# A change to a kernel

A Trainium2 kernel in Tile. Each change is traced through the code before it is run; then its result is given, and at the end why.

## The inputs

From the reference program:

~~~python
D_MODEL = 1024
BATCH = 1
SEQ = 256
DEPTH = 1
DEC_BATCH = 1
DEC_SEQ = 2048
PAST_LEN = 128
EPS = 1e-6
CHUNK = 64
GLA_HEADS = 4
GLA_DK = 32
GLA_DV = 64
GLA_RANK = 16
GLA_GATE_NORM = 16.0
GLA_QK = GLA_HEADS * GLA_DK
GLA_V = GLA_HEADS * GLA_DV
GLA_COLS = 2 * GLA_QK + 2 * GLA_V + 2 * GLA_RANK
RWKV_HEADS = 4
RWKV_HD = 64
RWKV_W = RWKV_HEADS * RWKV_HD
RWKV_W_RANK = 64
RWKV_A_RANK = 64
RWKV_G_RANK = 128
RWKV_LN_EPS = 64e-5
RWKV_COLS = 3 * RWKV_W + 2 * RWKV_W_RANK + 2 * RWKV_A_RANK + RWKV_G_RANK
SSD_HEADS = 8
SSD_HD = 64
SSD_INNER = SSD_HEADS * SSD_HD
SSD_STATE = 128
SSD_GROUPS = 2
SSD_CONV = 5
SSD_CONV_CH = SSD_INNER + 2 * SSD_GROUPS * SSD_STATE
SSD_COLS = SSD_INNER + SSD_CONV_CH + 2 * SSD_HEADS
D_MIX = GLA_V + RWKV_W + SSD_INNER
D_IN = GLA_COLS + RWKV_COLS + SSD_COLS
D_FF = -(-8 * D_MODEL // (3 * 256)) * 256
kernel_name = 'hybrid_gla_rwkv7_ssd_bidir_encoder'
~~~

The reference program's inputs, by name, type and shape:

~~~text
x_prompt: float32 [1, 256, 1024]
x_sample: float32 [1, 2048, 1024]
norm_mix: float32 [1, 1024]
w_in: float32 [1, 1024, 3504]
w_out: float32 [1, 1024, 1024]
gla_a_up: float32 [1, 2, 16, 128]
gla_a_bias: float32 [1, 2, 128]
gla_norm: float32 [1, 64]
rwkv_mu: float32 [1, 1152]
rwkv_w0: float32 [1, 2, 256]
rwkv_w_up: float32 [1, 2, 64, 256]
rwkv_a0: float32 [1, 2, 256]
rwkv_a_up: float32 [1, 2, 64, 256]
rwkv_g_up: float32 [1, 128, 256]
rwkv_k_k: float32 [1, 256]
rwkv_k_a: float32 [1, 256]
rwkv_r_k: float32 [1, 256]
rwkv_ln_g: float32 [1, 256]
rwkv_ln_b: float32 [1, 256]
ssd_conv_w: float32 [1, 5, 1024]
ssd_conv_b: float32 [1, 1024]
ssd_dt_bias: float32 [1, 2, 8]
ssd_A_log: float32 [1, 2, 8]
ssd_D: float32 [1, 8]
ssd_norm: float32 [1, 512]
norm_ffn: float32 [1, 1024]
ffn_gate: float32 [1, 1024, 2816]
ffn_up: float32 [1, 1024, 2816]
ffn_down: float32 [1, 2816, 1024]
final_norm: float32 [1024]
~~~

## The kernel

This version passes the check below. Parts that the changes do not touch are left out, as marked.

~~~python
from contextlib import ExitStack
import numpy as np
import concourse.bass as bass
import concourse.tile as tile
from concourse import mybir
F32 = mybir.dt.float32
F32R = mybir.dt.float32r
BF16 = mybir.dt.bfloat16
I8 = mybir.dt.int8
I32 = mybir.dt.int32
AF = mybir.ActivationFunctionType
ALU = mybir.AluOpType
PSUM = bass.MemoryType.PSUM
DRAM = bass.MemoryType.DRAM
P = 128
D = 1024
KD = D // P
DFF = 2816
FT = DFF // P
TB = 256
GS = 512
EPS = 1e-6
EM05 = float(np.exp(-0.5))
G_Q, G_K, G_V, G_G, G_A = 0, 128, 256, 512, 768
R0 = 800
S_Z, S_X, S_DT = 1952, 2464, 3488
def constants():
# ... lines 28 to 40 left out
    i64 = np.tile(np.eye(64, dtype=np.float32), (2, 1))
# ... lines 42 to 48 left out
    for b in (1, 2, 4, 8, 16, 32):
        low = (j // (2 * b) == t // (2 * b)) & ((j // b) % 2 == 1) & ((t // b) % 2 == 0)
        for n, x in ((f"w{b}f", low.T), (f"w{b}b", low)):
            ci.append(np.tile(x, (2, 1)).astype(np.float32))
# ... lines 53 to 57 left out
CF, CF_AT, CI, CI_AT = constants()
class Encoder:
    def __init__(self, ctx, tc, ins, y_prompt, y_sample):
# ... lines 61 to 66 left out
        pool = lambda n, b, **k: ctx.enter_context(tc.tile_pool(name=n, bufs=b, **k))
# ... lines 68 to 77 left out
    def tt(self, out, a, b, op, eng=None):
        (eng or self.nc.vector).tensor_tensor(out=out, in0=a, in1=b, op=op)
    def ts(self, out, a, s1, s2=None, op0=ALU.mult, op1=ALU.add, eng=None):
        e = eng or self.nc.vector
        if s2 is None:
            e.tensor_scalar(out=out, in0=a, scalar1=s1, scalar2=None, op0=op0)
        else:
            e.tensor_scalar(out=out, in0=a, scalar1=s1, scalar2=s2, op0=op0, op1=op1)
    def stt(self, out, a, s, b, op0, op1, eng=None):
        (eng or self.nc.vector).scalar_tensor_tensor(out=out, in0=a, scalar=s, in1=b, op0=op0, op1=op1)
    def act(self, out, in_, f, **k):
        self.nc.scalar.activation(out=out, in_=in_, func=f, **k)
    def copy(self, out, in_, eng):
        if eng == "a":
            self.nc.scalar.activation(out=out, in_=in_, func=AF.Copy)
        elif eng == "p":
            self.nc.gpsimd.tensor_copy(out=out, in_=in_)
        else:
            self.nc.vector.tensor_copy(out=out, in_=in_)
    def mm(self, out, lhsT, rhs, start=True, stop=True, tp=None, lax=False):
        self.nc.tensor.matmul(out, lhsT=lhsT, rhs=rhs, start=start, stop=stop, tile_position=tp, skip_group_check=lax)
    SLOT = {"av0": "b9", "av1": "b9x", "acc0": "b4a", "acc1": "b4b", "acc2": "b4c", "acc3": "b4d", "gate": "b4e",
# ... lines 100 to 103 left out
    FREE = {"N": "b4d", "T": "b4a", "gsq": "b9", "sth": "b4b", "sxd": "b9x"}
    def scan(self, out, mask, x):
        self.nc.vector.tensor_tensor_scan(out=out.rearrange("p a b -> p (a b)"), data0=mask[:].rearrange("p a b -> p (a b)"),
                                          data1=x, initial=0.0, op0=ALU.mult, op1=ALU.add)
    def m(self, shape, tag, dt=F32, bufs=1):
        slot = self.FREE.get(tag) if self.free else None
        slot = slot or self.SLOT.get(tag)
        if slot:
            tag, bufs = slot, 1
        self.uid = getattr(self, "uid", 0) + 1
        return self.mp.tile(shape, dt, tag=tag, name=f"{tag}_{self.uid}", bufs=bufs)
    def ps(self, pool, tag):
        self.uid = getattr(self, "uid", 0) + 1
        return pool.tile([P, 512], F32, tag=tag, name=f"{tag}_{self.uid}")
    def dense(self, wide=True):
        self.turn = (self.turn + wide) % 3
        return self.ps(self.gps, "g") if wide and self.turn == 0 else self.ps(self.dps, "d")
    def bc(self, ap, axis, n):
        a = ap.unsqueeze(axis)
        s = list(a.shape)
        s[axis] = n
        return a.to_broadcast(s)
    def setup(self):
        nc, ins, cp = self.nc, self.ins, self.cp
        o, w = CF_AT["ident"]
        ident = cp.tile([P, w], F32, name="ident")
# ... lines 130 to 132 left out
        self.rn = cp.tile([P, self.NT // P], F32, name="rn")
        dr = lambda s, n: self.dr.tile(s, F32, name=n, tag=n)
# ... lines 135 to 145 left out
    def setup_mixers(self):
        nc, ins, cp = self.nc, self.ins, self.cp
        o = CF_AT["ident"][1]
        cf = cp.tile([P, CF.shape[1] - o], F32, name="cf")
        nc.scalar.dma_start(out=cf[:], in_=ins["cf"][:, o:])
        self.c.update({n: cf[:, a - o:a - o + w] for n, (a, w) in CF_AT.items() if a >= o})
        ci = cp.tile([P, CI.shape[1]], I8, name="ci")
        cw = self.hp.tile([P, D], F32, tag="x", name="x", bufs=2)
# ... lines 154 to 156 left out
        def col(name, ap, n, scale=None):
            t = cp.tile([P, n], F32, name=name)
            with nc.allow_non_contiguous_dma(reason="parameters by channel"):
                nc.scalar.dma_start(out=t[:], in_=ap)
            return t
        def row(name, ap, n):
            t = cp.tile([P, n], F32, name=name)
            nc.scalar.dma_start(out=t[:], in_=ap.partition_broadcast(P))
            return t
        chan = lambda n: ins[n][0].rearrange("(t p) -> p t", p=P)
        self.mu = col("mu", chan("rwkv_mu"), 9)
        self.omu = cp.tile([P, 9], F32, name="omu")
        self.ts(self.omu[:], self.mu[:], -1.0, 1.0)
        self.hmu = cp.tile([P, 9], F32, name="hmu")
# ... lines 171 to 173 left out
        self.hw0 = cp.tile([P, 4], F32, name="hw0")
        self.ts(self.hw0[:], w0[:], 0.5)
        self.ha0 = cp.tile([P, 4], F32, name="ha0")
# ... lines 177 to 179 left out
        self.oka = cp.tile([P, 2], F32, name="oka")
# ... lines 181 to 184 left out
        self.wup = cp.tile([P, 256], F32, name="wup")
        nc.scalar.dma_start(out=self.wup[:], in_=ins["rwkv_w_up"][0].rearrange("d r c -> (d r) c"))
        self.aup = cp.tile([P, 256], F32, name="aup")
        nc.scalar.dma_start(out=self.aup[:], in_=ins["rwkv_a_up"][0].rearrange("d r c -> (d r) c"))
        self.gup = cp.tile([P, 256], F32, name="gup")
        nc.scalar.dma_start(out=self.gup[:], in_=ins["rwkv_g_up"][0])
        self.gla_up = cp.tile([32, 256], F32, name="gla_up")
# ... lines 192 to 195 left out
        self.gnorm = cp.tile([P, 1], F32, name="gnorm")
        for e in range(2):
            nc.scalar.dma_start(out=self.gnorm[64 * e:64 * e + 64, :], in_=ins["gla_norm"][0].rearrange("(p o) -> p o", o=1))
        cw = cp.tile([P, 8, 5], F32, name="cw")
# ... lines 200 to 202 left out
        self.cw = cp.tile([P, 8, 5], F32, name="cwh")
        self.ts(self.cw[:], cw[:], 0.5)
        cb = col("cb", chan("ssd_conv_b"), 8)
        self.cb = cp.tile([P, 8], F32, name="cbh")
# ... lines 207 to 209 left out
        self.A = cp.tile([P, 16], F32, name="Aneg")
# ... lines 211 to 214 left out
        def const(v, name):
            t = cp.tile([P, 1], F32, name=name)
            nc.vector.memset(t[:], v)
            return t
        self.k1 = const(1.0, "k1")
        self.m64 = cp.tile([P, 4, 64], BF16, name="m64")
        nc.vector.memset(self.m64[:], 1.0)
        nc.vector.memset(self.m64[:, :, 0:1], 0.0)
        self.m128 = cp.tile([P, 2, 128], BF16, name="m128")
        nc.vector.memset(self.m128[:], 1.0)
        nc.vector.memset(self.m128[:, :, 0:1], 0.0)
    def gain(self, name):
        if getattr(self, "gained", None) != name:
            self.gained, self.g = name, self.hp.tile([P, D], F32, tag="gain", name="gain")
            self.nc.gpsimd.dma_start(out=self.g[:], in_=self.ins[name][0].partition_broadcast(P))
        return self.g[:]
    def seq(self, b):
        return (0, self.Lp) if b * TB < self.Lp else (self.Lp, self.NT)
    def xrow(self, t):
        if t < self.Lp:
            return self.ins["x_prompt"][0, t:t + P, :], self.yp[0, t:t + P, :]
        t -= self.Lp
        return self.ins["x_sample"][0, t:t + P, :], self.ys[0, t:t + P, :]
    def panel(self, srcs, kt, pool=0):
        n = sum(w for _, w in srcs)
        nc, out = self.nc, []
        for k0 in range(0, kt, 4):
            kn = min(4, kt - k0)
            hi = self.wp.tile([P, 4, 256], F32R, tag="wh", name="wh", bufs=2)
            lo = self.wp.tile([P, 4, 256], F32R, tag="wl", name="wl", bufs=2)
            for j in range(0, kn, 2):
                raw = self.wp.tile([P, 2, 256], F32, tag="wr", name="wr", bufs=4)
# ... lines 247 to 251 left out
                self.copy(hi[:, j:j + 2, :n], raw[:, :, :n], "a")
                self.tt(lo[:, j:j + 2, :n], raw[:, :, :n], hi[:, j:j + 2, :n], ALU.subtract, nc.gpsimd if j == 2 and pool else None)
            out += [(hi[:, k], lo[:, k]) for k in range(kn)]
        return out
    def inv_rms(self, x, tag):
        ss = self.hp.tile([P, 4], F32, tag="ss", name="ss", bufs=2)
        for c in range(4):
            self.square(ss, c, x[:, 256 * c:256 * c + 256])
        return self.inv_rms4(ss, tag)
    def square(self, ss, c, x):
        junk = self.hp.tile([P, 256], BF16, tag="junk", name="junk")
        self.act(junk[:], x, AF.Square, accum_out=ss[:, c:c + 1])
    def inv_rms4(self, ss, tag, y=None):
        self.tt(ss[:, 0:2], ss[:, 0:2], ss[:, 2:4], ALU.add)
        self.tt(ss[:, 0:1], ss[:, 0:1], ss[:, 1:2], ALU.add)
        return self.rsqrt(ss[:, 0:1], 1.0 / D, tag, y)
    def rsqrt(self, x, scale, tag, y=None):
        t = self.hp.tile([P, 2], F32, tag=tag, name=tag, bufs=2)
        y, t = t[:, 0:1] if y is None else y, t[:, 1:2]
        self.newton(x, x, y, t, scale, EPS)
        return y
    def newton(self, s, x, y, t, scale, eps, wide=None):
        self.ts(x, s, scale, eps)
        self.ts(y.bitcast(I32), x.bitcast(I32), -0.5, float(0x5F3759DF))
        for i in range(3):
            self.tt(t, y, y, ALU.mult)
            self.stt(t, t, -0.5, x, ALU.mult, ALU.mult)
            out = y
            if wide is not None and i == 2:
                out, t, y = wide, *(self.bc(a, 2, wide.shape[2]) for a in (t, y))
            self.stt(out, t, 1.5, y, ALU.add, ALU.mult)
    def head_rs(self, sq, pool, tag, scale, eps):
        ps = self.ps(pool, tag)
        one = self.c["blk"].rearrange("p (h n) -> p h n", n=64)[:, :, 0]
        for i in range(4):
            self.mm(ps[:, 2 * i:2 * i + 2], sq[:, i // 2, i % 2 * P:(i % 2 + 1) * P], one)
        r = self.m([P, 3, 8], "hr", bufs=2)
        x, y, t = r[:, 0], r[:, 1], r[:, 2]
        w = sq[:].rearrange("p t n -> p (t n)")
        self.newton(ps[:, 0:8], x, y, t, scale, eps, w.rearrange("p (h n) -> p h n", n=64))
        for i in range(4):
            self.mm(ps[:, i * P:(i + 1) * P], w[:, i * P:(i + 1) * P], self.c["ident"])
        return ps[:].rearrange("p (t n) -> p t n", t=2)
    def norm_T(self, src, g, hT, i, rs=None):
        h = self.hp.tile([P, D], F32, tag="x", name="x", bufs=2)
# ... lines 297 to 301 left out
        def half(q):
            ps = self.ps(self.dps, "d")
            for k in range(4):
                self.nc.tensor.transpose(ps[:, k * P:(k + 1) * P], h[:, (4 * q + k) * P:(4 * q + k + 1) * P], self.c["ident"])
            v, ks = ps[:].rearrange("p (k n) -> p k n", k=4), slice(4 * q, 4 * q + 4)
            self.copy(hT[0][:, ks, cols], v, "a")
            self.tt(hT[1][:, ks, cols], v, hT[0][:, ks, cols], ALU.subtract)
        return half
    def new_hT(self):
        return [self.hp.tile([P, KD, GS], F32R, tag=f"hT{i}", name=f"hT{i}") for i in range(2)]
    def acc3(self, ps, lhs, rhs, kt):
        for k in range(kt):
            for a, b in ((0, 0), (0, 1), (1, 0)):
                self.mm(ps, lhs(k, a), rhs(k, b), start=k == 0 and a + b == 0, stop=k == kt - 1 and a == 1)
    def evac(self, out, in_):
        self.flip += 1
        self.copy(out, in_, "a" if self.flip % 2 else "v")
    def in_chan(self, hT, t0, n, cols, dst):
        w = self.ins["w_in"][0]
        pan = self.panel([(w[:, o:o + c], c) for o, c in cols], KD, 1)
        c0 = 0
        for dram, idx, rows in dst:
            ps = self.ps(self.dps, "d")
            self.acc3(ps[:rows, :n], lambda k, a: pan[k][a][:, c0:c0 + rows], lambda k, a: hT[a][:, k, :n], KD)
            ev = self.hp.tile([P, GS], F32, tag="ev", name="ev", bufs=3)
            self.evac(ev[:rows, :n], ps[:rows, :n])
            self.nc.sync.dma_start(out=dram[:rows, idx, t0:t0 + n], in_=ev[:rows, :n])
            c0 += rows
    def tok(self, lhs, pan, i, kt, wide=True):
        ps = self.dense(wide)
        self.acc3(ps[:, :256], lambda k, a: lhs[a][:, k, i * P:(i + 1) * P], lambda k, a: pan[k][a], kt)
        return ps[:, :256]
    def in_tok(self, hT, t0, n, off, dst, d0):
        pan = self.panel([(self.ins["w_in"][0][:, off:off + 256], 256)], KD, 1)
        for i in range(n // P):
            ps = self.tok(hT, pan, i, KD, False)
            ev = self.hp.tile([P, GS], F32, tag="ev", name="ev", bufs=3)
            self.evac(ev[:, :256], ps)
            self.nc.sync.dma_start(out=dst[t0 + i * P:t0 + (i + 1) * P, d0:d0 + 256], in_=ev[:, :256])
    def normed(self, t0, n, gain, src, rs=None):
        hT = self.new_hT()
        with self.tc.high_priority(offset=3000):
            for i in range(n // P):
                half = self.norm_T(src(t0 + i * P), gain, hT, i, rs and rs[t0 + i * P])
                half(0)
                half(1)
        return hT
# ... lines 349 to 352 left out
            return
        for i in range(4):
            self.in_chan(hT, t0, n, [(R0 + 256 * i, 256)], [(self.d_rk, 2 * i, P), (self.d_rk, 2 * i + 1, P)])
            yield
        self.in_chan(hT, t0, n, [(R0 + 1024, 128), (G_A, 32), (S_DT, 16)], [(self.d_rk, 8, P), (self.d_gl, 4, 48)])
        yield
        for i in range(4):
            self.in_chan(hT, t0, n, [(S_X + 256 * i, 256)], [(self.d_xb, 2 * i, P), (self.d_xb, 2 * i + 1, P)])
            yield
        self.in_chan(hT, t0, n, [(G_Q, 256)], [(self.d_gl, 0, P), (self.d_gl, 1, P)])
        yield
        self.in_tok(hT, t0, n, G_V, self.d_v, 0)
        yield
        if part == 2:
            yield from self.in_gates(hT, t0, n)
    def in_gates(self, hT, t0, n):
        self.in_chan(hT, t0, n, [(G_G, 256)], [(self.d_gl, 2, P), (self.d_gl, 3, P)])
        yield
        for i in range(2):
            self.in_tok(hT, t0, n, S_Z + 256 * i, self.d_z, 256 * i)
            yield
    def load_halo(self, t, dram, n, b, h):
        lo, hi = self.seq(b)
        a0, a1 = max(lo, b * TB - h), min(hi, b * TB + TB + h)
        o = a0 - (b * TB - h)
        self.nc.sync.dma_start(out=t[:, :, o:o + a1 - a0], in_=dram[:, :n, a0:a1])
        if o:
            self.nc.gpsimd.memset(t[:, :, 0:o], 0.0)
        e = o + a1 - a0
        if e < TB + 2 * h:
            self.nc.gpsimd.memset(t[:, :, e:TB + 2 * h], 0.0)
    def rwkv_prep(self, b):
        nc = self.nc
        p = self.m([P, 9, 260], "b9")
        pv = p[:, :, 0:258]
        self.load_halo(pv, self.d_rk, 9, b, 1)
        x = self.m([P, 9, 256], "b9x")
        self.tt(x, pv[:, :, 0:256], pv[:, :, 2:258], ALU.add)
        pc = pv[:, :, 1:257]
        for i in range(9):
            self.act(pc[:, i], pc[:, i], AF.Identity, scale=self.omu[:, i:i + 1])
            self.stt(x[:, i], x[:, i], self.hmu[:, i:i + 1], pc[:, i], ALU.mult, ALU.add)
        r, k, v = x[:, 0:2], x[:, 2:4], x[:, 4:6]
        self.act(x[:, 6], x[:, 6], AF.Tanh)
        self.act(x[:, 8], x[:, 8], AF.Tanh, scale=0.5)
        self.ts(x[:, 8], x[:, 8], 0.5, 0.5)
        sw, sa = self.m([P, 4, 256], "b4a"), self.m([P, 4, 256], "b4b")
        for dst, up, src, bias in ((sw, self.wup, 6, self.hw0), (sa, self.aup, 7, self.ha0)):
            for d in range(2):
                ps = self.ps(self.sps, "s")
                for t in range(2):
                    self.mm(ps[:, t * 256:(t + 1) * 256], up[64 * d:64 * d + 64, t * P:(t + 1) * P], x[64 * d:64 * d + 64, src])
                for t in range(2):
                    self.act(dst[:, 2 * d + t], ps[:, t * 256:(t + 1) * 256], AF.Tanh, scale=0.5, bias=bias[:, 2 * d + t:2 * d + t + 1])
        self.ts(sw[:], sw[:], -0.5 * EM05, -0.5 * EM05)
        self.ts(sa[:], sa[:], 0.5, 0.5)
        flat = p[:].rearrange("p a b -> p (a b)")
        cs = flat[:, 0:1024].rearrange("p (a b) -> p a b", a=16)
        for i in range(4):
            self.scan(cs[:, 4 * i:4 * i + 4], self.m64, sw[:, i])
        EP, EN = self.m([P, 16, 65], "b4d"), self.m([P, 16, 65], "b4e")
        for E, s in ((EP, 1.0), (EN, -1.0)):
            nc.gpsimd.memset(E[:, :, 0:1], 1.0)
            self.act(E[:, :, 1:65], cs, AF.Exp, scale=s)
        kn, sq = self.m([P, 2, 256], "b2a"), self.m([P, 2, 256], "psq")
        for t in range(2):
            self.act(kn[:, t], k[:, t], AF.Copy, scale=self.kk[:, t:t + 1])
        self.tt(sq[:], kn[:], kn[:], ALU.mult, self.nc.gpsimd)
        self.stt(kn[:], kn[:], -1.0, self.head_rs(sq, self.sps, "s", 1.0, 1e-12), ALU.mult, ALU.mult)
        kd = sw
        for t in range(2):
            self.act(kd[:].rearrange("p (d t) n -> p t d n", d=2)[:, t], sa[:].rearrange("p (d t) n -> p t d n", d=2)[:, t],
                     AF.Identity, scale=self.ka[:, t:t + 1], bias=self.oka[:, t:t + 1])
        for d in range(2):
            self.tt(kd[:, 2 * d:2 * d + 2], kd[:, 2 * d:2 * d + 2], k, ALU.mult)
            self.stt(sa[:, 2 * d:2 * d + 2], sa[:, 2 * d:2 * d + 2], -1.0, kn[:], ALU.mult, ALU.mult)
        c4 = lambda a: a.rearrange("p t (c n) -> p (t c) n", n=64)
        for d in (1, 0):
            if d:
                q = flat[:, 0:1032], flat[:, 1032:2056]
            else:
                q = self.m([P, 1032], "AR", bufs=2), self.m([P, 1024], f"BK{b % 2}")
            AR = q[0][:, 0:1024].rearrange("p (u s n) -> p u s n", u=8, s=2)
            BK = q[1][:, 0:1024].rearrange("p (u s n) -> p u s n", u=8, s=2)
            ep, en = EP[:, 8 * d:8 * d + 8], EN[:, 8 * d:8 * d + 8]
            if d == 0:
                ea, er, eb = ep[:, :, 0:64], ep[:, :, 1:65], en[:, :, 1:65]
            else:
                ea, er, eb = en[:, :, 1:65], en[:, :, 0:64], ep[:, :, 0:64]
            self.tt(AR[:, :, 0], c4(kn[:]), ea, ALU.mult)
            self.tt(AR[:, :, 1], c4(r), er, ALU.mult)
            self.tt(BK[:, :, 0], c4(sa[:, 2 * d:2 * d + 2]), eb, ALU.mult)
            self.tt(BK[:, :, 1], c4(kd[:, 2 * d:2 * d + 2]), eb, ALU.mult)
            self.copy(q[0][:, 1024:1032].unsqueeze(2), ep[:, :, 64:65], "p")
            if d:
                nc.scalar.dma_start(out=self.q_r[b][:], in_=flat[:, 0:2056])
        return q, x, sq
    def rwkv_values(self, b, x, sq):
        nc, r, k, v = self.nc, x[:, 0:2], x[:, 2:4], x[:, 4:6]
        gO = self.m([P, 2, 2, 256], "qo")
        ps = self.ps(self.cps, "c")
        for t in range(2):
            self.mm(ps[:, t * 256:(t + 1) * 256], self.gup[:, t * P:(t + 1) * P], x[:, 8])
        self.copy(gO[:, 1], ps[:].rearrange("p (t n) -> p t n", t=2), "a")
        for t in range(2):
            self.stt(sq[:, t], r[:, t], self.rk[:, t:t + 1], k[:, t], ALU.mult, ALU.mult)
        ps = self.ps(self.cps, "c")
        for t in range(2):
            self.mm(ps[:, t * 256:(t + 1) * 256], self.c["blk"], sq[:, t])
        self.tt(gO[:, 0], ps[:].rearrange("p (t n) -> p t n", t=2), v, ALU.mult)
        nc.scalar.dma_start(out=self.q_o[b][:, 512:1536], in_=gO[:].rearrange("p a t n -> p (a t n)"))
        UV = self.m([P, 4, 4, 64], "UV")
        for i in range(2):
            ps = self.ps(self.cps, "c")
            for c in range(2):
                for t in range(2):
                    nc.tensor.transpose(ps[0:64, c * 256 + t * P:c * 256 + (t + 1) * P],
                                        v[:, t, 64 * (2 * i + c):64 * (2 * i + c) + 64], self.c["ident"])
            self.copy(UV[64:128, 2 * i:2 * i + 2], ps[0:64, :].rearrange("p (c u n) -> p c u n", c=2, u=4), "a")
        nc.scalar.dma_start(out=self.q_v[b][:], in_=UV[64:128].rearrange("p c u n -> p (c u n)"))
        return UV
    def rwkv_local(self, q, d, N, T):
        nc = self.nc
        AR = q[0][:, 0:1024].rearrange("p (t c n) -> p t c n", t=2, c=4)
        BK = q[1][:].rearrange("p (t c n) -> p t c n", t=2, c=4)
        s = "fb"[d]
        SC, W, BKt = [], [], []
        for i in range(2):
            SC.append(self.m([P, 2, 2, 2, 128], f"SC{i}"))
            W.append(self.m([P, 4, 64], f"W{i}"))
            BKt.append(self.m([P, 2, 2, 2, 64], f"BKt{i}"))
        for e in range(2):
            nc.gpsimd.memset(N[64 * e:64 * e + 64, :, :, 64 - 64 * e:128 - 64 * e], 0.0)
        msk, mn = self.c["m" + s], self.c["lt" if d == 0 else "gt"]
        order = (0, 1) if d == 0 else (1, 0)
        for i in order:
            nc.gpsimd.tensor_copy(out=W[i][:], in_=self.bc(self.c["i64"], 1, 4))
            for e in range(2):
                ps = self.ps(self.sps, "s")
                for cc in range(2):
                    for t in range(2):
                        o = (2 * cc + t) * P
                        self.mm(ps[:, o:o + P], BK[64 * e:64 * e + 64, t, 2 * i + cc], AR[64 * e:64 * e + 64, t, 2 * i + cc])
                pv = ps[:].rearrange("p (c t n) -> p c t n", c=2, t=2)
                b2 = lambda a: self.bc(self.bc(a, 1, 2), 1, 2)
                h, cs, A = slice(64 * e, 64 * e + 64), slice(2 * i, 2 * i + 2), pv[0:64, :, :, 0:64]
                nc.vector.copy_predicated(out=W[i][h].rearrange("p (c t) n -> p c t n", c=2), mask=b2(self.ci["w1" + s][h]), data=A)
                self.tt(N[h, cs, :, h], A, b2(mn[0:64, 0:64]), ALU.mult)
                self.tt(SC[i][:, :, :, e], pv, b2(msk), ALU.mult)
        for e in range(2):
            ps, h = self.ps(self.sps, "s"), slice(64 * e, 64 * e + 64)
            for c in range(4):
                for t in range(2):
                    o = (2 * c + t) * 64
                    nc.tensor.transpose(ps[:, o:o + 64], BK[h, t, c], self.c["ident"][h, h])
            pv = ps[:].rearrange("p (i c t n) -> p i c t n", i=2, c=2, t=2)
            for i in order:
                self.copy(BKt[i][:, :, :, e], pv[:, i], "a")
        N = N.rearrange("p c t n -> p (c t) n")
        X = q[1][:, 0:1024].rearrange("p (u n) -> p u n", u=8)
        nc.gpsimd.memset(X, 0.0)
        fl = lambda a: a.rearrange("p u n -> p (u n)")
        def prod(L, us, R):
            ps = self.ps(self.sps, "s")
            for i, u in enumerate(range(us.start, us.stop)):
                for e in range(2):
                    h = slice(64 * e, 64 * e + 64)
                    self.mm(ps[h, i * 64:(i + 1) * 64], L[:, u, h], R[:, i])
            return ps[:, 0:256].rearrange("p (u n) -> p u n", u=4)
        for bl in (2, 4, 8, 16, 32):
            part = lambda a, k: a.rearrange("p u (g s n) -> p u g s n", s=2, n=bl)[:, :, :, k ^ d]
            tn = []
            for i in order:
                us = slice(4 * i, 4 * i + 4)
                nc.vector.transpose(out=fl(T[:, us]), in_=fl(W[i][:]))
                tn.append(prod(N, us, T[:, us]))
            for i, ps in zip(order, tn):
                us = slice(4 * i, 4 * i + 4)
                for e in range(2):
                    h = slice(64 * e, 64 * e + 64)
                    self.copy(part(X[h, us, h], 0), part(ps[h], 0), "a")
                nc.vector.copy_predicated(out=part(W[i][:], 1), mask=part(self.bc(self.ci[f"w{bl}{s}"], 1, 4), 1),
                                          data=part(prod(X, us, W[i][:]), 1))
        return AR, SC, BKt, W
    def rwkv_chain(self, d, q, UV, loc, S, put):
        AR = loc[0]
        WT = q[0][:, 1024:1032].rearrange("p (t c) -> p t c", t=2)
        pair = lambda a: a.rearrange("p (t n) -> p t n", t=2)
        units = [(t, e, slice(64 * e, 64 * e + 64), 2 * t + e) for t in range(2) for e in range(2)]
        chunk = lambda x, c: x[c // 2][:, c % 2].rearrange("p t e n -> p (t e) n")
        for i, c in enumerate(range(4) if d == 0 else range(3, -1, -1)):
            if i % 2 == 0:
                ps = self.ps(self.cps, "c")
                Z, U, Y = pair(ps[:, 0:128]), pair(ps[:, 128:256]), pair(ps[:, 256:512])
                ZV = self.m([P, 2, 2, 64], "Z")
                V = ps[:, 256:512].rearrange("p (c t n) -> p c t n", c=2, t=2)
                for k in (0, 1):
                    j = 2 * (c // 2) + k
                    for t, e, h, u in units:
                        self.mm(V[h, k, t], chunk(loc[1], j)[64:128, u, 0:64], UV[64:128, j, u])
                self.copy(ZV[:], V, "a")
            N, Zs = Z, ZV[:, c % 2]
            SC, BKt = chunk(loc[1], c), chunk(loc[2], c)
            W = loc[3][c // 2][:, 2 * (c % 2):2 * (c % 2) + 2]
            wt = WT[:, :, c:c + 1].to_broadcast([P, 2, 64])
            o = slice(64 * (c % 2), 64 * (c % 2) + 64)
            if d == 1:
                S2 = self.m([P, 2, 64], "S", bufs=4)
                self.tt(S2[:], S, wt, ALU.mult)
                S = S2[:]
            for t, e, h, u in units:
                self.mm(Z[h, t], AR[h, t, c, 0:64], S[h, t])
            for t, e, h, u in units:
                self.mm(Y[h, t, o], S[h, t], AR[h, t, c, 64:128], start=t == 0, stop=False, lax=True)
            self.tt(Zs, Z, Zs, ALU.add)
            for t, e, h, u in units:
                self.mm(U[h, t], W[h, t], Zs[h, t], start=False, lax=True)
            UVe = UV[0:64, c].rearrange("p (t e) n -> p t e n", e=2)
            self.copy(UVe[:, :, 0], U[0:64], "a")
            self.copy(UVe[:, :, 1], U[64:128], "v")
            for t, e, h, u in units:
                self.mm(N[h, t], BKt[:, u], UV[:, c, u], start=False, lax=True)
            for t, e, h, u in units:
                self.mm(Y[h, t, o], UV[:, c, u], SC[:, u, 64:128], start=False, lax=True)
            Sn = self.m([P, 2, 64], "S", bufs=4)
            self.tt(Sn[:], N, S, ALU.add)
            if d == 0:
                self.tt(Sn[:], Sn[:], wt, ALU.mult)
            S = Sn[:]
            if i % 2:
                put(slice(128 * (c // 2), 128 * (c // 2) + 128), Y)
        return S
    def gla_a(self, b, st):
        nc, S = self.nc, st["g"]
        p = self.m([P, 5, 256], "b9")
        ga, gb = self.m([P, 2, 2, 256], "ga"), self.m([P, 2, 2, 256], "gb")
        t0 = b * TB
        nc.sync.dma_start(out=p[:, 0:2], in_=self.d_gl[:, 0:2, t0:t0 + TB])
        nc.sync.dma_start(out=p[0:48, 4], in_=self.d_gl[0:48, 4, t0:t0 + TB])
        vt = self.m([P, 2, 256], "gv")
        nc.sync.dma_start(out=vt[:], in_=self.d_v[t0:t0 + TB, :].rearrange("(c p) n -> p c n", p=P))
        ps = self.ps(self.gps, "g")
        pv = ps[:].rearrange("p (d n) -> p d n", d=2)
        for d in range(2):
            self.mm(pv[:, d], self.gla_up[:, d * P:(d + 1) * P], p[0:32, 4])
        la, ab = ga[:, 0], ga[:, 1]
        for d in range(2):
            self.ts(la[:, d], pv[:, d], self.gb[:, d:d + 1], 0.0, ALU.add, ALU.min)
            self.act(ab[:, d], pv[:, d], AF.Abs, bias=self.gb[:, d:d + 1])
        self.act(ab, ab, AF.Exp, scale=-1.0)
        self.act(ab, ab, AF.Ln, bias=self.k1[:])
        self.tt(la, la, ab, ALU.subtract)
        cs = gb[:, 0].rearrange("p d (c n) -> p (d c) n", c=2)
        for d in range(2):
            self.scan(cs[:, 2 * d:2 * d + 2], self.m128, la[:, d])
        qg = self.m([P, 902], "qg")
        sc = self.m([P, 2, 4], "gsc")
        self.act(sc[:, 0].unsqueeze(2), cs[:, :, 63:64], AF.Exp, scale=1.0 / 16)
        self.act(sc[:, 1].unsqueeze(2), cs[:, :, 127:128], AF.Exp, scale=1.0 / 16)
        lm = self.m([P, 4], "glm")
        self.tt(lm[:].unsqueeze(2), cs[:, :, 127:128], cs[:, :, 63:64], ALU.subtract)
        self.act(lm[:], lm[:], AF.Exp, scale=1.0 / 16)
        self.copy(qg[:, 896:898], sc[:, 0, 2:4], "p")
        self.copy(qg[:, 898:900], sc[:, 1, 2:4], "p")
        self.copy(qg[:, 900:902], lm[:, 2:4], "p")
        D_ = gb[:, 1].rearrange("p d (c n) -> p (d c) n", c=2)
        mid = lambda a, o: cs[:, a:a + 2, 63:64].to_broadcast([P, 2, 128])
        self.tt(D_[:, 0:2], cs[:, 0:2], mid(0, 0), ALU.subtract)
        self.tt(D_[:, 2:4], cs[:, 2:4], la[:, 1].rearrange("p (c n) -> p c n", c=2), ALU.subtract)
        self.tt(D_[:, 2:4], D_[:, 2:4], mid(2, 0), ALU.subtract)
        xp, xn = la, ab
        self.act(xp, gb[:, 1], AF.Exp, scale=1.0 / 16)
        self.act(xn, gb[:, 1], AF.Exp, scale=-1.0 / 16)
        qd, kd = gb[:, 0], gb[:, 1]
        sc_q = float(32 ** -0.5)
        self.stt(qd[:, 0], p[:, 0], sc_q, xp[:, 0], ALU.mult, ALU.mult)
        self.stt(qd[:, 1], p[:, 0], sc_q, xn[:, 1], ALU.mult, ALU.mult)
        self.tt(kd[:, 0], p[:, 1], xn[:, 0], ALU.mult)
        self.tt(kd[:, 1], p[:, 1], xp[:, 1], ALU.mult)
        self.copy(qg[:, 512:768], qd[:, 1], "p")
        og = qg[:, 0:512].rearrange("p (t n) -> p t n", t=2)
        gP = self.m([P, 6, 128], "gP")
        for c in range(2):
            yield
            cc = slice(c * P, (c + 1) * P)
            Pm, kt = gP[:, 0:4], gP[:, 4:6]
            up = self.ps(self.gps, "g")
            for d in range(2):
                nc.tensor.transpose(up[:, (d + 1) * P:(d + 2) * P], kd[:, d, cc], self.c["ident"])
            self.copy(kt, up[:, P:3 * P].rearrange("p (d n) -> p d n", d=2), "v")
            for d in range(2):
                for h in range(4):
                    self.mm(up[32 * h:32 * h + 32, d * 64:d * 64 + 64], kt[:, d, 32 * h:32 * h + 32], vt[:, c, 64 * h:64 * h + 64], tp=(0, 32 * h))
            self.copy(qg[:, 768 + 64 * c:832 + 64 * c], up[:, 64:128], "a")
            Se = self.m([P, 64], "gSe", bufs=2)
            self.ts(Se[:], S, sc[:, 1, c:c + 1], eng=nc.gpsimd)
            Sn = self.m([P, 64], "gS", bufs=3)
            self.stt(Sn[:], up[:, 0:64], lm[:, c:c + 1], Se[:], ALU.mult, ALU.add)
            pf, pb = self.ps(self.gps, "g"), self.ps(self.gps, "g")
            qx = []
            for d, pp in ((0, pf), (1, pb)):
                qx.append(ga[:, d].rearrange("p c (h n) -> p (c h) n", h=2))
                self.tt(qx[d], self.bc(qd[:, d, cc], 1, 4), self.bc(self.c["hm"], 2, 128), ALU.mult, nc.gpsimd if d else None)
                self.mm(pp[:], kd[:, d, cc], ga[:, d].rearrange("p c n -> p (c n)"))
            self.copy(Pm, pf[:].rearrange("p (h n) -> p h n", h=4), "a")
            nc.vector.copy_predicated(out=Pm, mask=self.bc(self.ci["gt"], 1, 4), data=pb[:].rearrange("p (h n) -> p h n", h=4))
            Sm = self.m([P, 64], "gSm", bufs=2)
            self.ts(Sm[:], S, sc[:, 0, c:c + 1])
            O = self.ps(self.gps, "g")
            Ov = O[:, 0:256].rearrange("p (t n) -> p t n", t=2)
            for h in range(4):
                t, e = h // 2, h % 2
# ... lines 665 to 670 left out
    def gla_b(self, b, S):
# ... lines 672 to 677 left out
        for c in (1, 0):
# ... lines 679 to 681 left out
            O = self.ps(self.aps, "a")
            Ov = O[:, 0:256].rearrange("p (t n) -> p t n", t=2)
            qx = self.m([P, 4, 128], "gqxb")
            self.tt(qx[:], self.bc(qg[:, 512 + c * P:512 + (c + 1) * P], 1, 4), self.bc(self.c["hm"], 2, 128), ALU.mult, nc.gpsimd)
            for h in range(4):
                t, e = h // 2, h % 2
                self.mm(Ov[64 * e:64 * e + 64, t], Sm[:], qx[:, h])
            self.tt(o[:, :, cc], Ov, o[:, :, cc], ALU.add)
            Se = self.m([P, 64], "gSe", bufs=2)
            self.ts(Se[:], S, qg[:, 898 + c:899 + c], eng=nc.gpsimd)
            Sn = self.m([P, 64], "gS", bufs=3)
            self.stt(Sn[:], qg[:, 768 + 64 * c:832 + 64 * c], qg[:, 896 + c:897 + c], Se[:], ALU.mult, ALU.add)
            S = Sn[:]
        sq = self.m([P, 2, 256], "gsq")
        self.tt(sq[:], o, o, ALU.mult, nc.gpsimd)
        self.stt(sq[:], o, self.gnorm[:], self.head_rs(sq, self.aps, "a", 1.0 / 64, EPS), ALU.mult, ALU.mult)
        th = self.m([P, 2, 256], "gth")
# ... lines 699 to 753 left out
    def ssd_chunk(self, b, c, cc, xc, dt, da, dd, ex, cu, S, big):
# ... lines 755 to 769 left out
        ex, cu, f, r = ex[:, c], cu[:, c], da[:, c, 0:8], da[:, c, 8:16]
        cb = self.m([P, 2, 128], "scb")
        self.copy(cb[:].rearrange("p g n -> p (g n)"), cbp[:, 256:512], "a")
        G = part(0, 1024, 8)
        for g in range(2):
            hs = slice(4 * g, 4 * g + 4)
            wp = self.ps(self.aps, "a")
            sides = []
            for i, (tri, msk, src) in enumerate((("le", "gt", f), ("ge", "lt", r))):
                rh = part(1024 + 512 * i, 512, 4)
                self.tt(rh, self.bc(self.c[tri], 1, 4), self.bc(src[:, hs], 2, 128), ALU.mult, nc.gpsimd if i else None)
                sides.append((self.c[msk], rh))
            wv = wp[:].rearrange("p (h n) -> p h n", h=4)
            for q in range(2):
                for e in range(2):
                    o, (m, rh) = slice(64 * e, 64 * e + 64), sides[e ^ q]
                    if q:
                        self.mm(wv[o, :, o], m[:, o], rh[:, :, o], start=False)
                    else:
                        self.mm(wv[o], m[:, o], rh, stop=False)
            E = part(1024 if g else 512, 512, 4)
            self.act(E, wv, AF.Exp)
            for h in range(4):
                i = 4 * g + h
                self.act(G[:, i], self.c["le"], AF.Identity, scale=dd[:, c, i:i + 1], bias=dt[:, c, 8 + i:9 + i])
            self.tt(E, E, self.bc(cb[:, g], 1, 4), ALU.mult)
            self.tt(G[:, hs], G[:, hs], E, ALU.mult)
        yd = self.ps(self.aps, "a")
        for h in range(8):
            self.mm(yd[:, h * 64:(h + 1) * 64], G[:, h], xs[:, h])
        yo = self.ps(self.aps, "a")
        for g in range(2):
            self.mm(yo[:, g * 256:(g + 1) * 256], xc[:, 6 + g, cc], S[:, 4 * g:4 * g + 4].rearrange("p h n -> p (h n)"))
        yv = qs[:, 0:512].rearrange("p (h n) -> p h n", h=8)
        self.tt(yv, yo[:].rearrange("p (h n) -> p h n", h=8), self.bc(ex[:, 0:8], 2, 64), ALU.mult)
        self.tt(qs[:, 0:512], yd[:], qs[:, 0:512], ALU.add)
        xd = self.m([P, 8, 64], "sxd")
        self.tt(xd[:], xs[:], self.bc(self.sD[:], 2, 64), ALU.mult, nc.gpsimd)
        self.tt(yv, yv, xd[:], ALU.add, nc.gpsimd)
        self.copy(qs[:, 512:520], ex[:, 8:16], "p")
        nc.scalar.dma_start(out=self.q_s[2 * b + c][:, 1040:1296].rearrange("p (g n) -> p g n", g=2), in_=xc[:, 6:8, cc])
        self.copy(qs[:, 1032:1040], ex[:, 40:48], "p")
        Sn = None
        for d in range(2):
            xu = part(1024 if d else 1536, 512, 8)
            self.tt(xu, xs[:], self.bc(cu[:, 8 * d:8 * d + 8], 2, 64), ALU.mult, nc.gpsimd)
            up = self.ps(self.aps, "a")
            for g in range(2):
                self.mm(up[:, g * 256:(g + 1) * 256], Bt[:, g], xu[:, 4 * g:4 * g + 4].rearrange("p h n -> p (h n)"))
            if d == 0:
                Sn = self.m([P, 8, 64], "sS", bufs=2)
                self.tt(Sn[:], S, self.bc(ex[:, 32:40], 2, 64), ALU.mult, nc.gpsimd)
                self.tt(Sn[:], up[:].rearrange("p (h n) -> p h n", h=8), Sn[:], ALU.add)
            else:
                self.copy(qs[:, 520:1032], up[:], "a")
        nc.scalar.dma_start(out=self.q_s[2 * b + c][:, 0:1040], in_=qs[:])
        return Sn[:]
    def ssd_b(self, b, c, S):
        nc = self.nc
        qs = self.m([P, 1040], "qsb")
        nc.sync.dma_start(out=qs[:], in_=self.q_s[2 * b + c][:, 0:1040])
        C = self.m([P, 256], "sC")
        nc.sync.dma_start(out=C[:], in_=self.q_s[2 * b + c][:, 1040:1296])
        z = self.m([P, 512], "sz")
        nc.sync.dma_start(out=z[:], in_=self.d_z[b * TB + c * P:b * TB + (c + 1) * P, :])
        th = self.m([P, 512], "sth")
        self.act(th[:], z[:], AF.Tanh, scale=0.5)
        self.stt(z[:], th[:], 1.0, z[:], ALU.add, ALU.mult)
        yo = self.ps(self.aps, "a")
        for g in range(2):
            self.mm(yo[:, g * 256:(g + 1) * 256], C[:, g * P:(g + 1) * P], S[:, 4 * g:4 * g + 4].rearrange("p h n -> p (h n)"))
        t = self.m([P, 8, 64], "sxd")
        self.tt(t[:], yo[:].rearrange("p (h n) -> p h n", h=8), self.bc(qs[:, 512:520], 2, 64), ALU.mult)
        tv = t[:].rearrange("p h n -> p (h n)")
        self.tt(tv, tv, qs[:, 0:512], ALU.add)
        self.stt(tv, tv, 0.5, z[:], ALU.mult, ALU.mult)
        ss = self.m([P, 1], "sss")
        self.act(z[:], tv, AF.Square, accum_out=ss[:])
        self.stt(tv, tv, self.rsqrt(ss[:], 1.0 / 512, "srs"), self.snorm[:], ALU.mult, ALU.mult)
        Sn = self.m([P, 8, 64], "sS", bufs=2)
        self.tt(Sn[:], S, self.bc(qs[:, 1032:1040], 2, 64), ALU.mult, nc.gpsimd)
        self.tt(Sn[:], Sn[:], qs[:, 520:1032].rearrange("p (h n) -> p h n", h=8), ALU.add, nc.gpsimd)
        return tv, Sn[:]
    def zeros(self, shape, tag):
        t = self.m(shape, tag, bufs={"S": 4, "gS": 3, "sS": 2}[tag])
        self.nc.vector.memset(t[:], 0.0)
        return t[:]
    def states(self):
        return {"r": self.zeros([P, 2, 64], "S"), "g": self.zeros([P, 64], "gS"), "s": self.zeros([P, 8, 64], "sS")}
    def pass_a(self, b, st):
        q, x, sq = self.rwkv_prep(b)
        loc = self.rwkv_local(q, 0, self.m([P, 4, 2, 128], "NF")[:], self.m([P, 8, 64], f"BK{1 - b % 2}")[:])
        UV = self.rwkv_values(b, x, sq)
        y = self.m([P, 2, 256], "qy")
        st["r"] = self.rwkv_chain(0, q, UV, loc, st["r"], lambda o, Y: self.copy(y[:, :, o], Y, "a"))
        self.nc.scalar.dma_start(out=self.q_o[b][:, 0:512], in_=y[:].rearrange("p t n -> p (t n)"))
        both = {"g": self.gla_a(b, st), "s": self.ssd_a(b, st)}
        for n in "sgggss":
            next(both[n], None)
    def pass_b(self, b, st):
        nc = self.nc
        t0 = b * TB
        self.free = t0 >= self.last
        mix = [self.m([P, KD, TB], f"mix{i}", F32R) for i in range(2)]
        def put(k0, kn, src, cols):
            self.copy(mix[0][:, k0:k0 + kn, cols], src, "a")
            self.tt(mix[1][:, k0:k0 + kn, cols], src, mix[0][:, k0:k0 + kn, cols], ALU.subtract)
        oc = slice(0, TB)
        q = self.m([P, 1032], "AR", bufs=2), self.m([P, 1024], f"BK{b % 2 if self.free else 0}")
        nc.sync.dma_start(out=q[0][:], in_=self.q_r[b][:, 0:1032])
        nc.sync.dma_start(out=q[1][:], in_=self.q_r[b][:, 1032:2056])
        UV = self.m([P, 4, 4, 64], "UV")
        nc.sync.dma_start(out=UV[64:128].rearrange("p c u n -> p (c u n)"), in_=self.q_v[b][:])
        y = self.m([P, 2, 256], "qy")[:]
        nc.sync.dma_start(out=y.rearrange("p t n -> p (t n)"), in_=self.q_o[b][:, 0:512])
        gO = self.m([P, 2, 2, 256], "qo")
        nc.sync.dma_start(out=gO[:].rearrange("p a t n -> p (a t n)"), in_=self.q_o[b][:, 512:1536])
        loc = self.rwkv_local(q, 1, self.m([P, 4, 2, 128], "N")[:], self.m([P, 8, 64], "T")[:])
        st["r"] = self.rwkv_chain(1, q, UV, loc, st["r"], lambda o, Y: self.tt(y[:, :, o], Y, y[:, :, o], ALU.add))
        ps = self.ps(self.sps, "s")
        for t in range(2):
            self.mm(ps[:, t * 256:(t + 1) * 256], self.c["blk"], y[:, t])
        p2 = lambda a: a.rearrange("p (t n) -> p t n", t=2)
        self.stt(y, p2(ps[:]), -1.0 / 64, y, ALU.mult, ALU.add)
        sq = self.m([P, 2, 256], "b2a")
        self.tt(sq[:], y, y, ALU.mult, nc.gpsimd)
        self.tt(y, y, self.head_rs(sq, self.sps, "s", 1.0 / 64, 64e-5), ALU.mult)
        for t in range(2):
            self.stt(y[:, t], y[:, t], self.lng[:, t:t + 1], gO[:, 0, t], ALU.mult, ALU.add)
            self.stt(y[:, t], y[:, t], self.lnb[:, t:t + 1], gO[:, 1, t], ALU.add, ALU.mult)
        put(2, 2, y, oc)
        og, st["g"] = self.gla_b(b, st["g"])
        put(0, 2, og, oc)
        for c in (1, 0):
            tv, st["s"] = self.ssd_b(b, c, st["s"])
            ps = self.ps(self.aps, "a")
            for i in range(4):
                nc.tensor.transpose(ps[:, i * P:(i + 1) * P], tv[:, i * P:(i + 1) * P], self.c["ident"])
            put(4, 4, ps[:].rearrange("p (k n) -> p k n", k=4), slice(c * P, (c + 1) * P))
        return mix
    def out_proj(self, b, mix):
        nc, t0 = self.nc, b * TB
        ss = [self.hp.tile([P, 4], F32, tag="so", name="so", bufs=4) for _ in range(2)]
        for c in range(4):
            cs = slice(256 * c, 256 * c + 256)
            pan = self.panel([(self.ins["w_out"][0][:, cs], 256)], KD)
            for i in range(2):
                x = self.hp.tile([P, 256], F32, tag="ev", name="xo", bufs=3)
                nc.sync.dma_start(out=x[:], in_=self.xrow(t0 + i * P)[0][:, cs])
                self.tt(x[:], self.tok(mix, pan, i, KD, t0 >= self.Lp), x[:], ALU.add)
                nc.scalar.dma_start(out=self.d_x2[t0 + i * P:t0 + (i + 1) * P, cs], in_=x[:])
                self.square(ss[i], c, x[:])
        for i in range(2):
            self.rs2[t0 + i * P] = self.inv_rms4(ss[i], "rn", self.rn[:, t0 // P + i:t0 // P + i + 1])
    def ffn(self, t0, n, after=None, inside=False):
        nc, ins = self.nc, self.ins
        nt = n // P
        rows = lambda a: a.rearrange("p (c n) -> p c n", c=4)
        g = self.gain("norm_ffn")
        hT = self.ready.pop(t0, None) or self.normed(t0, n, g, lambda t: self.d_x2[t:t + P, :], self.rs2)
        if inside:
            av = [hT[i][:, 0:4, n:] for i in range(2)]
            acc = [rows(self.hp.tile([P, D], F32, tag="x", name="x", bufs=2)[:]) for _ in range(nt)]
        else:
            acc = [rows(self.m([P, D], f"acc{i}")[:]) for i in range(nt)]
        ss = [self.hp.tile([P, 4], F32, tag="sf", name="sf", bufs=4) for _ in range(nt)]
        for i in range(nt):
            nc.sync.dma_start(out=acc[i], in_=rows(self.d_x2[t0 + i * P:t0 + (i + 1) * P, :]))
        f0 = 0
        for fn in [2] + [4] * ((FT - 2) // 4):
            if not inside:
                av = [self.m([P, 4, GS], f"av{i}", F32R) for i in range(2)]
            for f in range(0, fn, 2):
                cs = slice((f0 + f) * P, (f0 + f + 2) * P)
                if inside:
                    gate = self.hp.tile([P, 2, n], F32, tag="ev", name="gate", bufs=3)
                else:
                    gate = self.m([P, 2, GS], "gate")
                for name in ("ffn_gate", "ffn_up"):
                    pan = self.panel([(ins[name][0][:, cs], 256)], KD)
                    for j in range(2):
                        ps = self.dense(not inside)
                        self.acc3(ps[:, :n], lambda k, a: pan[k][a][:, j * P:(j + 1) * P], lambda k, a: hT[a][:, k, :n], KD)
                        if name == "ffn_gate":
                            self.act(gate[:, j, :n], ps[:, :n], AF.Tanh, scale=0.5)
                            self.stt(gate[:, j, :n], gate[:, j, :n], 1.0, ps[:, :n], ALU.add, ALU.mult)
                        else:
                            self.stt(gate[:, j, :n], ps[:, :n], 0.5, gate[:, j, :n], ALU.mult, ALU.mult)
                            self.copy(av[0][:, f + j, :n], gate[:, j, :n], "a")
                            self.tt(av[1][:, f + j, :n], gate[:, j, :n], av[0][:, f + j, :n], ALU.subtract)
            for c in range(4):
                half = None
                if f0 + fn == FT and after and c < after[1] // P:
                    with self.tc.high_priority(offset=3000):
                        t = after[0] + c * P
                        ready = self.ready.get(after[0]) or self.ready.setdefault(after[0], self.new_hT())
                        half = self.norm_T(self.d_x2[t:t + P, :], g, ready, c, self.rs2[t])
                cs = slice(256 * c, 256 * c + 256)
                pan = self.panel([(ins["ffn_down"][0][f0 * P:(f0 + fn) * P, cs], 256)], fn)
                for i in range(nt):
                    self.tt(acc[i][:, c], self.tok(av, pan, i, fn, not inside), acc[i][:, c], ALU.add)
                    if f0 + fn == FT:
                        self.square(ss[i], c, acc[i][:, c])
                    if half and i * 2 % nt == 0:
                        with self.tc.high_priority(offset=3000):
                            half(i * 2 // nt)
            f0 += fn
            if f0 < FT:
                yield
        g = self.m([P, D], "gate")
        nc.gpsimd.dma_start(out=g[:], in_=ins["final_norm"].partition_broadcast(P))
        for i in range(nt):
            self.stt(acc[i], acc[i], self.inv_rms4(ss[i], "rf"), rows(g[:]), ALU.mult, ALU.mult)
            nc.scalar.dma_start(out=rows(self.xrow(t0 + i * P)[1]), in_=acc[i])
    def run(self):
        self.setup()
        prompt = [(t, min(GS, self.Lp - t)) for t in range(0, self.Lp, GS)]
        sample = [(t, min(GS, self.NT - t)) for t in range(self.Lp, self.NT, GS)]
        done, st, sb, self.rs2, self.ready = 0, None, None, {}, {}
        def first(end):
            nonlocal done, st
            while done < self.NB:
                lo, hi = self.seq(done)
                need = (done + 1) * TB
                if need > end or (need == end and need != hi):
                    break
                if done * TB == lo:
                    st = self.states()
                self.pass_a(done, st)
                done += 1
        def second(t0, n):
            nonlocal sb
            mix = None
            for b in range((t0 + n) // TB - 1, t0 // TB - 1, -1):
                if (b + 1) * TB == self.seq(b)[1]:
                    sb = self.states()
                if mix is not None:
                    self.out_proj(b + 1, mix)
                mix = self.pass_b(b, sb)
                self.free = False
                yield
            self.out_proj(t0 // TB, mix)
        def run(*steps):
            steps = list(steps)
            while steps:
                for s, k in list(steps):
                    for _ in range(k):
                        if next(s, steps) is steps:
                            steps.remove((s, k))
                            break
        def emit(steps, k=None):
            while (k is None or k > 0) and next(steps, steps) is not steps:
                k = k and k - 1
# ... lines 1023 to 1052 left out
_INS = ["x_prompt", "x_sample", "norm_mix", "w_in", "w_out", "gla_a_up", "gla_a_bias", "gla_norm",
# ... lines 1054 to 1056 left out
def build(inputs):
# ... lines 1058 to 1060 left out
    for name in _INS + ["cf", "ci"]:
        a = np.ascontiguousarray({"cf": CF, "ci": CI}[name] if name in ("cf", "ci") else inputs[name])
        arrays[f"in_{name}"] = a
        ins[name] = nc.dram_tensor(f"in_{name}", a.shape, mybir.dt.from_np(a.dtype), kind="ExternalInput").ap()
    outs = [nc.dram_tensor(n, inputs[x].shape, F32, kind="ExternalOutput").ap()
# ... lines 1066 to 1069 left out
def kernel(**inputs):
    from concourse.bass_utils import run_bass_kernel_spmd
    nc, arrays = build(inputs)
    r = run_bass_kernel_spmd(nc, [arrays], core_ids=[0])
    return r.results[0]["y_prompt"], r.results[0]["y_sample"]
~~~

## The check

Each version is built for the chip and then run in the instruction-level simulator with its race detector on. The run must end, and the outputs must be finite and agree with the reference within bounds. A version can fail by a data race, a semaphore race, a deadlock, NaN or inf, wrong values, a read of memory that it has not written, or a refusal by the build. The simulator fills memory that was never written with NaN and refuses most reads of bytes that still belong to an earlier tile. Tile gives a tile its slot at its first write; tiles of one tag take their slots in the order in which the code first writes them, while other ready work may be reordered; a deadlock over slots is found when the kernel is built.

## Change 1, to the kernel above

~~~diff
--- before.py
+++ after.py
@@ -462,6 +462,7 @@
         self.tt(gO[:, 0], ps[:].rearrange("p (t n) -> p t n", t=2), v, ALU.mult)
         nc.scalar.dma_start(out=self.q_o[b][:, 512:1536], in_=gO[:].rearrange("p a t n -> p (a t n)"))
         UV = self.m([P, 4, 4, 64], "UV")
+        nc.gpsimd.memset(UV[0:64], 0.0)
         for i in range(2):
             ps = self.ps(self.cps, "c")
             for c in range(2):
@@ -549,7 +550,7 @@
                 for k in (0, 1):
                     j = 2 * (c // 2) + k
                     for t, e, h, u in units:
-                        self.mm(V[h, k, t], chunk(loc[1], j)[64:128, u, 0:64], UV[64:128, j, u])
+                        self.mm(V[h, k, t], chunk(loc[1], j)[:, u, 0:64], UV[:, j, u])
                 self.copy(ZV[:], V, "a")
             N, Zs = Z, ZV[:, c % 2]
             SC, BKt = chunk(loc[1], c), chunk(loc[2], c)
~~~

### Trace

1. The hunks, in order.
- Hunk 1, `rwkv_values`: adds `nc.gpsimd.memset(UV[0:64], 0.0)` on the SBUF tile of tag "UV", shape [128, 4, 4, 64] fp32, partitions 0 to 63.
- Hunk 2, `rwkv_chain`: the V matmul contracts over 128 partitions instead of 64 to 127. It newly reads partitions 0 to 63 of `SC0`/`SC1` (columns 0:64) and of `UV[:, j, u]`. The output `V[h, k, t]` in PSUM tag "c" is unchanged.

2. Is the memset legal? UV comes from `self.mp.tile(...)` and is already the source of a DMA (`in_=UV[64:128]...`), so it is SBUF. The Trainium skill, page "PSUM — Partial Sum Buffer", bars GpSimd from PSUM only, so the operand is allowed. The memset becomes the first write of the tile, at the place where the tile is created, so the order of first writes in tag "UV" stays that of the code. Its GpSimd neighbours are the memset of `X` in `rwkv_local` before it and the `gla_a` copies after it; they touch other tiles. No tile is added, so space does not grow.

3. Is the wider matmul legal? lhsT is `chunk(loc[1], j)[:, u, 0:64]`, [128, 64]; rhs is `UV[:, j, u]`, [128, 64]; both start at partition 0. The output has 64 partitions starting at `64*e` and 64 fp32 columns, inside one bank. K = 128, M = 64, N = 64 fit the array.

4. Are the SC rows 0 to 63 written? `self.tt(SC[i][:, :, :, e], pv, b2(msk), ALU.mult)` writes all 128 partitions for e = 0, 1 and i = 0, 1, from a full `ps[:, o:o + P]` product. Those bytes hold values before the chain starts, in both directions.

5. Who calls `rwkv_chain`, and with which UV? Two callers.
- `pass_a`: `UV = self.rwkv_values(b, x, sq)`, then `rwkv_chain(0, ...)`.
- `pass_b`: `UV = self.m([P, 4, 4, 64], "UV")`, then `nc.sync.dma_start(out=UV[64:128]...)`, then `rwkv_chain(1, ...)`. `rwkv_values` is not called there.

6. Forward direction, d = 0, c = 0, 1, 2, 3.
- i = 0, c = 0: j = 0, 1. `UV[0:64, 0]` and `UV[0:64, 1]` hold the memset's zeros.
- c = 0 then writes `UVe = UV[0:64, c]`, chunk 0 only; c = 1 writes chunk 1.
- i = 2, c = 2: j = 2, 3. Neither chunk has been written by `UVe` yet, so both still hold zeros.
- i = 3, c = 3: no V matmul.
The new rows add SC times zero, and V keeps its value. Tile orders the memset before the reads, and the reads before the `UVe` copies of the same chunks, since these accesses overlap in one tile. The forward pass is sound.

7. Backward direction, d = 1, c = 3, 2, 1, 0.
- i = 0, c = 3: j = `2 * (c // 2) + k` = 2, 3. The first V matmul has k = 0, t = 0, e = 0, u = 0 and reads `UV[:, 2, 0]`, partitions 0 to 127.
- Writers of this new tile so far: only the DMA into `UV[64:128]`. `q_v[b]` was itself stored from `UV[64:128]` alone.
- The writes to the lower half, `self.copy(UVe[:, :, 0], U[0:64], "a")` and `self.copy(UVe[:, :, 1], U[64:128], "v")`, come later in the trip and cover chunk 3 only; chunk 2 is written at i = 1.
- i = 2, c = 1: j = 0, 1, likewise read before any write.
So partitions 0 to 63 are read before this tile has written them.

8. What do those bytes hold? "UV" is not in `FREE`, and `bufs=1`, so the `pass_b` tile takes a slot used before. The rest of `SLOT` (lines 100 to 103) and the call order in `run` are left out. `pass_b(b)` loads `q_r[b]`, `q_v[b]` and `q_o[b]`, which `pass_a(b)` stores, so a `pass_a` tile of the same name came first in that slot, with its lower half fully written by the memset and the `UVe` copies. The bytes belong to an earlier tile, and the simulator refuses such a read. The zeros do not survive either: the earlier chain replaced all four chunks with U values.

9. Remaining places. The later reads `self.mm(N[h, t], BKt[:, u], UV[:, c, u], ...)` and `self.mm(Y[h, t, o], UV[:, c, u], ...)` follow the `UVe` copies of the same c and are unchanged. The `start` flags on the "c" bank are untouched, and the V output covers the same partitions and columns. The store to `q_v[b]` reads only the upper half. No wait is removed.

10. Weighing. The build should accept both hunks, and every `pass_a` block should run as before. The fault of step 7 is certain on every schedule: the first `pass_b` reaches the V matmul at c = 3 and reads `UV[0:64, 2, 0]`, bytes still owned by an earlier tile. That refusal is expected first; wrong values or NaN could only follow had the read gone through.

Verdict before the run: it reads memory that it has not written, or goes out of bounds (chance of passing: 2 in 100).

### Result

The version read memory that it had not written, or went out of bounds.

~~~text
RuntimeError: Attempt to read data for sbuf tensor UV_205_3372 (id: 417) accessed memory that's potentially conflicting with
  - UV_89_1793 (line 114, 
~~~

## Trying a fix

Steps 7 and 8 found this fault. The message names sbuf tensor UV_205_3372, likely the `pass_b` tile that only a DMA into `UV[64:128]` has filled, and UV_89_1793 (line 114, where `m` creates tiles) as the earlier tile in conflict; the text is cut there. `pass_b` needs its own zeroed lower half.

~~~diff
--- before.py
+++ after.py
@@ -881,4 +881,5 @@
         nc.sync.dma_start(out=q[1][:], in_=self.q_r[b][:, 1032:2056])
         UV = self.m([P, 4, 4, 64], "UV")
+        nc.gpsimd.memset(UV[0:64], 0.0)
         nc.sync.dma_start(out=UV[64:128].rearrange("p c u n -> p (c u n)"), in_=self.q_v[b][:])
         y = self.m([P, 2, 256], "qy")[:]
~~~

The memset gives every `pass_b` tile zeros in partitions 0 to 63. At c = 3 the V matmuls read chunks 2 and 3, at c = 1 chunks 0 and 1, each before its `UVe` copies, so the added terms are zero against finite SC rows. The first write of the tile stays at the same place and no space is added. The remaining risk is a tile with the slot shared through an unprinted line, which seems small. Chance of passing: 93 in 100.

The patched version passed the check.

The run confirms that zeroing the lower half of UV in `pass_b` clears the refusal and that values stay within bounds with both widened operands; the patched version was not run on a chip. It cures the fault, keeps both hunks whole, and gives up only one more GpSimd memset per `pass_b` block. Both printed callers of `rwkv_chain` are covered. The message alone did not tie the refused tile to `pass_b`. The patch touches only that caller's tiles, so its pass does.

## Why change 1 failed

The rule comes from the check: for most reads, a tile's bytes must be written under that tile before they are read, and zeros written under an earlier tile of the slot do not count. In the passing kernel the slice `[64:128]` on both operands kept the V matmul off the half that `pass_b` had not written.

Whether a chip would be harmed too depends on the code of `msk`, whose table is left out: the values left by an earlier tile of the slot would meet SC rows 0 to 63 and add wrong terms to V, unless `msk` zeroes columns 0:64 of those rows (not run).

The trace in hindsight. Step 7 decided it: it followed the second caller to its own tile. Step 2 names the `gla_a` copies as the next GpSimd work after the memset, which the code does not support: `for n in "sgggss"` starts `ssd_a` first, and its body is left out. Nothing rests on it.

Step 8 rested on left-out lines: the full `SLOT` table and the order in `run`. The message's two names settle that the tag stays "UV" and that an earlier tile of it owned the bytes; they do not say which caller made either tile. The first run settles that the build accepts both hunks (steps 2 and 3). The patched version supports step 6 in the simulator, together with the backward direction. Whether the old U values of step 8 would add wrong terms to V was not run, and it depends on the left-out mask `msk`.

To carry over. When a matmul's contraction is widened over more partitions on the assumption that the extra rows are zero, list every caller of that function and check that in each caller's own tile those partitions have been zeroed and are still zero when each widened matmul reads them, in both loop directions.
